# A change to a kernel

A Trainium2 kernel in raw Bass. Each change is traced through the code before it is run; then its result is given, and at the end why.

## The inputs

From the reference program:

~~~python
D_MODEL = 1024
BATCH = 1
SEQ = 512
DEPTH = 2
MIX_W = 768
XATT_HEADS = 4
XATT_DH = 64
XATT_W = XATT_HEADS * XATT_DH
MEM_LEN = 256
CONV_K = 3
ML_HEADS = 6
ML_DH = MIX_W // ML_HEADS
CHUNK = 128
D_IN_CONV = 3 * MIX_W + XATT_W
D_IN_MLSTM = 4 * MIX_W + 2 * ML_HEADS + XATT_W
N_CONV = (DEPTH + 1) // 2
N_MLSTM = DEPTH // 2
N_EXPERTS = 32
N_GROUPS = 8
EXPERTS_PER_GROUP = N_EXPERTS // N_GROUPS
TOP_K = 2
D_FF = 512
MOE_BLOCK = 128
ALPHA = (2.0 * DEPTH) ** 0.25
BETA = (8.0 * DEPTH) ** -0.25
LN_EPS = 1e-5
kernel_name = "hybrid_conv_mlstm_xattn_moe_deepnorm"
_drawn_inputs = setup_inputs
def setup_inputs(seed: int = 0) -> dict:
    key = jax.random.key(seed)
    ks = jax.random.split(key, 20)
    f32 = jnp.float32
    nrm = lambda k, s, sc: jax.random.normal(k, s, f32) * sc
    gate_i = nrm(ks[5], (N_MLSTM, ML_HEADS), 0.1)
    gate_f = jax.random.uniform(ks[6], (N_MLSTM, ML_HEADS), f32, 3.0, 6.0)
    return {
        "x": nrm(ks[0], (BATCH, SEQ, D_MODEL), 1.0),
        "mem": nrm(ks[1], (BATCH, MEM_LEN, D_MODEL), 1.0),
        "conv_w_in": nrm(ks[2], (N_CONV, D_MODEL, D_IN_CONV), D_MODEL ** -0.5),
        "conv_w": nrm(ks[3], (N_CONV, CONV_K, MIX_W), CONV_K ** -0.5),
        "mlstm_w_in": nrm(ks[4], (N_MLSTM, D_MODEL, D_IN_MLSTM), D_MODEL ** -0.5),
        "mlstm_gate_b": jnp.concatenate([gate_i, gate_f], axis=-1),
        "mlstm_norm_g": 1.0 + nrm(ks[7], (N_MLSTM, MIX_W), 0.02),
        "w_kv_mem": nrm(ks[8], (DEPTH, D_MODEL, 2 * XATT_W), D_MODEL ** -0.5),
        "w_out": nrm(ks[9], (DEPTH, MIX_W + XATT_W, D_MODEL), (MIX_W + XATT_W) ** -0.5 * BETA),
        "ln1_g": 1.0 + nrm(ks[10], (DEPTH, D_MODEL), 0.02),
        "ln1_b": nrm(ks[11], (DEPTH, D_MODEL), 0.02),
        "ln2_g": 1.0 + nrm(ks[12], (DEPTH, D_MODEL), 0.02),
        "ln2_b": nrm(ks[13], (DEPTH, D_MODEL), 0.02),
        "router_w": nrm(ks[14], (D_MODEL, N_EXPERTS), D_MODEL ** -0.5),
        "router_b": nrm(ks[15], (N_EXPERTS,), 0.01),
        "w_gate": nrm(ks[16], (DEPTH, N_EXPERTS, D_MODEL, D_FF), D_MODEL ** -0.5),
        "w_up": nrm(ks[17], (DEPTH, N_EXPERTS, D_MODEL, D_FF), D_MODEL ** -0.5),
        "w_down": nrm(ks[18], (DEPTH, N_EXPERTS, D_FF, D_MODEL), D_FF ** -0.5 * BETA),
    }
def setup_inputs(seed=0):
    import zlib
    import numpy as np
    out = dict(_drawn_inputs(seed))
    spreads = {}
    factors = {'mlstm_norm_g': 3.743}
    for name, (base, spread) in spreads.items():
        noise = np.random.default_rng([zlib.crc32(name.encode()), seed]).standard_normal(out[name].shape)
        drawn = base * np.exp(spread * noise) if base else spread * noise
        out[name] = __import__('jax').numpy.asarray(drawn.astype(out[name].dtype))
    for name, factor in factors.items():
        out[name] = (out[name] * factor).astype(out[name].dtype)
    return out
~~~

## The kernel

This version passes the check below. Parts that the changes do not touch are left out, as marked.

~~~python
import concourse.bass as bass
from concourse import mybir
from contextlib import ExitStack
F32 = mybir.dt.float32
BF16 = mybir.dt.bfloat16
I32 = mybir.dt.int32
U32 = mybir.dt.uint32
ALU = mybir.AluOpType
ACT = mybir.ActivationFunctionType
AX = mybir.AxisListType
P = 128
D_MODEL = 1024
SEQ = 512
DEPTH = 2
# ... lines 15 to 19 left out
ML_HEADS = 6
ML_DH = MIX_W // ML_HEADS
CHUNK = 128
N_CHUNKS = SEQ // CHUNK
N_EXPERTS = 32
N_GROUPS = 8
PER_GROUP = N_EXPERTS // N_GROUPS
D_FF = 512
ALPHA = (2.0 * DEPTH) ** 0.25
LN_EPS = 1e-5
TT = SEQ // P
KT = D_MODEL // P
MT = MEM_LEN // P
BLK = 64
# ... lines 34 to 36 left out
BIG = 1e30
class Chain:
# ... lines 39 to 42 left out
    def then(self, ins):
        ins.then_inc(self.sem, 1)
        self.n += 1
        at = self.n if self.turn is None else self.n + self.turn * self.per
        self.eng.wait_ge(self.sem, at)
# ... lines 48 to 53 left out
def build_trunk(nc, x, mem, conv_w_in, conv_w, mlstm_w_in, mlstm_gate_b, mlstm_norm_g, w_kv_mem, w_out,
                ln1_g, ln1_b, ln2_g, ln2_b, router_w, router_b, w_gate, w_up, w_down, out, stop=99):
    ctx = ExitStack()
    with ctx:
        phase_sems = []
        def sb(name, shape, dt=F32, at=ctx):
            return at.enter_context(nc.sbuf_tensor(name, shape, dt))
        def sem(name, at=ctx):
            if at is ctx:
                return ctx.enter_context(nc.semaphore(name))
# ... lines 64 to 71 left out
        x_sb = sb("x_sb", [P, TT, D_MODEL])
        xT = sb("xT", [P, KT, SEQ])
        ident = sb("ident", [P, P])
        future_big = sb("future_big", [P, P])
        before = sb("before", [P, P], BF16)
        ones_bf = sb("ones_bf", [P, P], BF16)
        row_of_block = sb("row_of_block", [P, BLK])
        expert_base = sb("expert_base", [P, N_EXPERTS])
        down_from_32 = sb("down_from_32", [P, N_EXPERTS])
# ... lines 81 to 87 stand in the diff
        conv_taps = sb("conv_taps", [P, 3, MIX_W // P])
        norm_g_sb = sb("norm_g_sb", [P, ML_HEADS])
        gate_bias = sb("gate_bias", [ML_HEADS, 2])
        kmT = sb("kmT", [P, 2, MEM_LEN])
        vm = sb("vm", [P, MT, XATT_W])
        slots = sb("slots", [P, TT, 2], U32)
        gates = sb("gates", [P, TT, 2])
        pos_or_none = sb("pos_or_none", [P, TT, N_EXPERTS])
        block_rows = sb("block_rows", [P, N_EXPERTS], U32)
        gate_of_expert = sb("gate_of_expert", [P, TT, N_EXPERTS])
        most_rows = sb("most_rows", [1, 1], I32)
        bank = [ctx.enter_context(nc.psum_tensor(f"bank{i}", [P, 512], F32)) for i in range(8)]
# ... lines 100 to 106 left out
        dve_chain, act_chain, pool_chain = (Chain(sem(n)) for n in ("dve_chain", "act_chain", "pool_chain"))
# ... lines 108 to 120 left out
        def load_gate_up(eng, l, e, r, done):
            part = ring[:, r * W_EXP:r * W_EXP + 2 * W_MAT].rearrange("p (m h x) -> p m h x", m=2, h=2)
            for m, w in ((0, w_gate), (1, w_up)):
                src = w[l, bass.ds(e, 1)].rearrange("o (h p c) f -> p (o h) (c f)", h=2, p=P)
                eng.dma_start(part[:, m], src).then_inc(done, 16)
        def load_down(eng, l, e, r, done):
            part = ring[:, r * W_EXP + 2 * W_MAT:(r + 1) * W_EXP].rearrange("p (f x) -> p f x", f=2)
            src = w_down[l, bass.ds(e, 1)].rearrange("o (f p c) d -> p (o f) (c d)", f=2, p=P)
            eng.dma_start(part, src).then_inc(done, 16)
        class Attention:
# ... lines 131 to 134 left out
                    sem(f"att_{n}_{tag}", at) for n in ("scored", "maxed", "exped", "normed", "turned", "copied",
                                                        "valued", "out"))
            def pe(self, pe, step, h):
                rows = slice(64 * (h % 2), 64 * (h % 2) + 64)
# ... lines 139 to 163 left out
            def dve(self, dve, step, h):
                if step == "S":
                    dve.wait_ge(self.scored, h + 1)
# ... lines 167 to 173 left out
                    nc.vector.tensor_scalar(self.top[:, 4:8], self.top[:, 0:4], -XATT_DH ** -0.5, None,
                                            ALU.mult).then_inc(self.maxed, 1)
                    dve.wait_ge(self.exped, h + 1)
                    dve_chain.then(nc.vector.reciprocal(self.inv[:, :], self.total[:, :]))
                    nc.vector.tensor_tensor(self.probs[:, :, :], self.probs[:, :, :],
                                            self.inv[:, :].unsqueeze(2).broadcast_to([P, TT, MEM_LEN]),
                                            ALU.mult).then_inc(self.normed, 1)
# ... lines 181 to 186 left out
                else:
                    dve.wait_ge(self.valued, h + 1)
                    rows = slice(64 * (h % 2), 64 * (h % 2) + 64)
                    nc.vector.tensor_copy(headsT[rows, 6 + h // 2, :], bank[5][rows, :]).then_inc(self.out, 1)
            def act(self, act, step, h):
# ... lines 192 to 195 left out
                    act.wait_ge(self.turned, h)
                for t in range(TT):
                    last = nc.scalar.activation(self.probs[:, t, :], bank[6 + t // 2][:, (t % 2) * 256:(t % 2) * 256 + 256],
# ... lines 199 to 217 stand in the diff
            with ph:
                s = lambda n: sem(n, ph)
                slab = [R0[:, i * 6144:(i + 1) * 6144].rearrange("p (k j n) -> p k j n", k=KT, j=3) for i in range(2)]
# ... lines 221 to 226 left out
                kmT0 = sb("kmT0", [P, 2, MEM_LEN], at=ph)
                vm0 = sb("vm0", [P, MT, XATT_W], at=ph)
                qmT = sb("qmT0", [P, 2, SEQ], at=ph)
                cgate = sb("cgate", [P, 2, SEQ], at=ph)
                u = sb("u", [P, 2, SEQ + 2], at=ph)
                cv = sb("cv", [P, 2, SEQ], at=ph)
                vec = (sb("att_top0", [P, 8], at=ph), sb("att_sum0", [P, 4], at=ph), sb("att_inv0", [P, 4], at=ph))
# ... lines 234 to 236 left out
                script = [("tm", g) for g in range(4)] + [("km", 0, 0), ("km", 0, 1), ("vm", 0, 0), ("vm", 0, 1)]
# ... lines 238 to 253 left out
                with nc.Block() as block:
                    @block.gpsimd
                    def _(pool):
# ... lines 257 to 277 left out
                        for j in range(2):
                            half = both_halves[:, j, :].rearrange("p (h r) -> p h r", h=2)
# ... lines 280 to 366 left out
                    def _(act):
                        act_chain.bind(act)
                        groups = n = 0
                        for st in script:
                            kind = st[0]
                            if kind in ("tm", "tx"):
                                act.wait_ge(turned, groups + 1)
                                dst = (memT[:, 2 * st[1]:2 * st[1] + 2, :].rearrange("p k m -> p (k m)")
# ... lines 375 to 379 left out
                            else:
                                if kind in on_act:
                                    act.wait_ge(projected, n + 1)
                                    o = bank[2 + n % UB]
                                    if kind == "km":
                                        dst, o = (kmT0, kmT)[st[1]][:, st[2], :], o[:, 0:256]
                                    elif kind == "vm":
                                        dst, o = (vm0, vm)[st[1]][:, st[2], :], o[:, 0:256]
                                    elif kind == "qm":
                                        dst, o = qmT[:, st[1], :], o[:, :]
                                    else:
                                        dst, o = cgate[:, st[1] % 2, :], o[:, :]
                                        if st[1] >= 2:
                                            act.wait_ge(by_dve, 2 * st[1] - 3)
                                    nc.scalar.copy(dst, o).then_inc(by_act, 1)
                                n += 1
                    @block.vector
                    def _(dve):
# ... lines 398 to 402 left out
                        for st in script:
# ... lines 404 to 406 left out
                            elif kind in ("xin", "bg"):
# ... lines 408 to 410 left out
                                if kind == "xin":
                                    evacuated(dve, n - 1)
                                    ins = nc.vector.tensor_tensor(ub[:, 2:SEQ + 2], cgate[:, f % 2, :], o[:, :], ALU.mult)
                                    ins.then_inc(by_dve, 1)
                                    dve.wait_ge(by_dve, 2 * f + 1)
                                    then(nc.vector.tensor_scalar(cb, ub[:, 0:SEQ], conv_taps[:, 0, f:f + 1], None, ALU.mult))
                                    for j in (1, 2):
                                        then(nc.vector.scalar_tensor_tensor(cb, ub[:, j:SEQ + j], conv_taps[:, j, f:f + 1],
                                                                            cb, ALU.mult, ALU.add))
                                else:
                                    nc.vector.tensor_tensor(headsT[:, f, :], cb, o[:, :], ALU.mult).then_inc(by_dve, 1)
# ... lines 422 to 424 left out
        def out_and_route_phase(l):
            ph = ExitStack()
            ph.callback(end_phase)
# ... lines 428 to 449 stand in the diff
                        for row, dst in ((ln1_g, ln_g), (ln1_b, ln_b)):
                            sp.dma_start(dst[:, :], row[l].unsqueeze(0).broadcast_to([P, D_MODEL])).then_inc(in_ln, 16)
                        for e in (0, 1):
                            load_gate_up(sp, l, e, e, in_gu[l][e])
                            load_down(sp, l, e, e, in_dn[l][e])
                        for t in range(TT):
                            sp.wait_ge(normed, t + 1)
                            sp.dma_start(x1_dram[l].rearrange("(t p h) d -> p t (h d)", t=TT, h=2)[:, t, :],
                                         x_sb[:, t, :]).then_inc(stored, 16)
                        sp.wait_ge(out_done, 2 * TT)
# ... lines 460 to 465 stand in the diff
                        for kind, t in script:
                            if kind == "O":
                                for n in range(2):
                                    if t >= 2:
                                        pe.wait_ge(summed, 2 * (t - 2) + n + 1)
# ... lines 471 to 475 left out
                            elif kind == "T":
                                pe.wait_ge(normed, t + 1)
                                for b in range(2):
                                    if t:
                                        pe.wait_ge(copied, 2 * t - 1 + b)
                                    for j in range(4):
                                        k = 4 * b + j
# ... lines 483 to 489 stand in the diff
                                for k in range(KT):
# ... lines 491 to 512 stand in the diff
                                                    start=True, stop=True)
# ... lines 514 to 522 stand in the diff
                                    nc.scalar.copy(xT[:, 4 * b:4 * b + 4, t * P:(t + 1) * P],
                                                   bank[4 + b][:, :].rearrange("p (k s) -> p k s", k=4)).then_inc(copied, 1)
                            elif kind == "R":
                                act.wait_ge(routed, t + 1)
                                nc.scalar.activation(score[:, t, :], bank[6][:, t * 32:(t + 1) * 32],
                                                     ACT.Sigmoid).then_inc(scored, 1)
                    @block.vector
                    def _(dve):
# ... lines 531 to 616 stand in the diff
            with ph:
                s = lambda n: sem(f"{n}_{l}", ph)
                flat = xT[:, :, :].rearrange("p k s -> p (k s)")
                part = lambda i, n: flat[:, i:i + n]
# ... lines 621 to 623 left out
                hid = [sb(f"hid{i}_{l}", [P, 256], at=ph) for i in range(3)]
                hidT = [sb(f"hidT{i}_{l}", [P, 2, P], at=ph) for i in range(3)]
                y = [sb(f"y{i}_{l}", [P, 512], at=ph) for i in range(3)]
# ... lines 627 to 634 left out
                    def _(sp):
                        def load(e, r):
                            sp.wait_ge(gu_done, e - 2)
                            load_gate_up(sp, l, e, r, in_gu[l][r])
                            sp.wait_ge(y_done, e - 2)
                            load_down(sp, l, e, r, in_dn[l][r])
                        with sp.Fori(0, 9) as i:
                            for r in range(3):
                                load(3 * i + (3 + r), r)
                        load(30, 0)
                        load(31, 1)
                    @block.gpsimd
                    def _(pool):
                        for e in range(N_EXPERTS):
                            if e >= 3:
                                pool.wait_ge(xturned, e - 2)
                            nc.gpsimd.indirect_dma_start(xg[e % 3], None, x1_dram[l],
                                                         bass.IndirectOffsetOnAxis(ap=block_rows[:, e:e + 1], axis=0)
                                                         ).then_inc(gathered[e % 3], 16)
# ... lines 654 to 778 left out
        def later_blocks_phase(l):
            ph = ExitStack()
            ph.callback(end_phase)
            with ph:
# ... lines 783 to 801 left out
                def turns(eng, step, begin=None):
                    top = eng.value_load(most_rows[0:1, 0:1], min_val=0, max_val=SEQ)
# ... lines 804 to 816 left out
                with nc.Block() as block:
                    @block.sync
                    def _(sp):
                        def step(e, n, b):
                            sp.wait_ge(y_done, n + 1)
                            load_gate_up(sp, l, e, 1, in_gu1)
                            load_down(sp, l, e, 1, in_dn1)
                        turns(sp, step)
                    @block.gpsimd
                    def _(pool):
                        def step(e, n, b):
                            pool.wait_ge(xturned, n + 1)
                            pool.wait_ge(code_read, n + 1)
                            nc.gpsimd.tensor_tensor(rows_idx, idx, no_rows, ALU.add).then_inc(indexed, 1)
                            pool.drain()
                            nc.gpsimd.indirect_dma_start(xg, None, x1_dram[l],
                                                         bass.IndirectOffsetOnAxis(ap=rows_idx, axis=0)).then_inc(gathered, 16)
                        turns(pool, step)
# ... lines 835 to 888 left out
                    def _(act):
                        def step(e, n, b):
                            act.wait_ge(gu_done, n + 1)
                            nc.scalar.activation(silu, bank[2][:, 0:256], ACT.Silu).then_inc(activated, 1)
                        turns(act, step)
                    @block.vector
                    def _(dve):
# ... lines 896 to 900 left out
                        def begin(b):
                            V.tensor_scalar(later_rows, later_rows, float(BLK), None, ALU.add).then_inc(moved, 1)
                        def step(e, n, b):
# ... lines 904 to 906 left out
                            V.tensor_tensor(mark, col(pos_or_none), later_rows.unsqueeze(1).broadcast_to([P, TT, BLK]),
                                            ALU.is_equal).then_inc(marked, 1)
                            dve.wait_ge(marked, n + 1)
                            V.tensor_tensor(gated, mark, col(gate_of_expert), ALU.mult).then_inc(gated_half, 1)
                            dve.wait_ge(gated_half, n + 1)
                            V.tensor_scalar(gated2[:, :, 0, :], gated, 1.0 / ALPHA, None, ALU.mult)
                            V.tensor_scalar(gated2[:, :, 1, :], gated, 1.0 / ALPHA, None, ALU.mult).then_inc(gated_ready, 1)
                            dve.wait_ge(coded, n + 1)
                            V.tensor_reduce(code[0:64, :], bank[0][0:64, 0:2], AX.X, ALU.add)
                            V.tensor_reduce(code[64:128, :], bank[1][64:128, 0:2], AX.X, ALU.add).then_inc(code_summed, 1)
                            dve.wait_ge(code_summed, n + 1)
                            V.tensor_tensor(idx, code, half_of_row[:, :], ALU.add).then_inc(code_read, 1)
# ... lines 919 to 923 left out
                            V.tensor_tensor(hid, silu, bank[2][:, 256:512], ALU.mult).then_inc(hid_done, 1)
# ... lines 925 to 928 left out
                            for t in range(TT):
                                dve.wait_ge(combined, 4 * n + t + 2)
                                for m in range(2):
                                    part = x_sb[:, t, 512 * m:512 * m + 512]
                                    last = V.tensor_tensor(part, part, bank[6 + m][:, :], ALU.add)
# ... lines 934 to 936 left out
        def combine_phase(l):
            ph = ExitStack()
            ph.callback(end_phase)
            last_layer = l == DEPTH - 1
            with ph:
                s = lambda n: sem(f"{n}_{l}", ph)
                ln_g, ln_b = sb(f"ln2_g_{l}", [P, D_MODEL], at=ph), sb(f"ln2_b_{l}", [P, D_MODEL], at=ph)
# ... lines 944 to 950 stand in the diff
                        for t in range(TT):
                            for g in range(2):
# ... lines 953 to 958 stand in the diff
                            sp.dma_start(dst[:, :], row[l].unsqueeze(0).broadcast_to([P, D_MODEL])).then_inc(in_ln, 16)
                        if last_layer:
                            for t in range(TT):
                                sp.wait_ge(normed, t + 1)
                                sp.dma_start(out[0].rearrange("(t p) d -> p t d", t=TT)[:, t, :],
                                             x_sb[:, t, :]).then_inc(stored, 16)
                            sp.wait_ge(stored, 16 * TT)
                    @block.vector
                    def _(dve):
                        dve_chain.bind(dve)
                        then = dve_chain.then
                        dve.wait_ge(in_ln, 32)
# ... lines 971 to 980 stand in the diff
                            for t in range(TT):
                                pe.wait_ge(normed, t + 1)
                                for b in range(2):
                                    if t:
                                        pe.wait_ge(copied, 2 * t - 1 + b)
                                    for j in range(4):
                                        k = 4 * b + j
                                        last = nc.tensor.transpose(bank[b][:, j * P:(j + 1) * P],
                                                                   x_sb[:, t, k * P:(k + 1) * P], ident[:, :])
# ... lines 990 to 997 stand in the diff
                                    nc.scalar.copy(xT[:, 4 * b:4 * b + 4, t * P:(t + 1) * P],
                                                   bank[b][:, :].rearrange("p (k s) -> p k s", k=4)).then_inc(copied, 1)
        def mlstm_phase():
# ... lines 1001 to 1003 left out
            with ph:
# ... lines 1005 to 1036 left out
                script = [("gates",), ("qm", 0), ("qm", 1), ("S", 0)]
# ... lines 1038 to 1059 left out
                    def _(pool):
                        pool_chain.bind(pool)
                        then = pool_chain.then
                        then(nc.gpsimd.memset(row_sel[:, :, :], 0.0))
                        then(nc.gpsimd.affine_select(out=row_sel[:, :, :], in_=row_sel[:, :, :], compare_op=ALU.not_equal,
                                                     fill=1.0, base=0, pattern=[[-1, ML_HEADS], [0, P]], channel_multiplier=1))
                        then(nc.gpsimd.memset(v_aug[:, :, :, ML_DH:HD], 1.0))
                        nc.gpsimd.memset(decay_out[:, :], 0.0).then_inc(consts, 1)
                    @block.sync
                    def _(sp):
                        for i, (c, w) in enumerate(slabs):
                            if i >= 3:
                                sp.wait_ge(projected, last_of_slab[i - 3] + 1)
                            sp.dma_start(slab[i % 3][:, :, 0:w], mlstm_w_in[0][:, c:c + w].rearrange("(k p) n -> p k n", p=P)
                                         ).then_inc(in_w[i % 3], 16)
                        sp.dma_start(w_out_sb, w_out[1].rearrange("(k p) n -> p k n", p=P)).then_inc(in_w_out[1], 16)
# ... lines 1076 to 1404 left out
                def _(sp):
                    sp.dma_start(out[0].rearrange("(t p) d -> p t d", t=TT), x_sb[:, :, :]).then_inc(done, 16)
                    sp.wait_ge(done, 16)
# ... lines 1408 to 1439 left out
~~~

## The check

Each version is built for the chip and then run in the instruction-level simulator with its race detector on. The run must end, and the outputs must be finite and agree with the reference within bounds. A version can fail by a data race, a semaphore race, a deadlock, NaN or inf, wrong values, a read of memory that it has not written, or a refusal by the build. The simulator fills memory that was never written with NaN and refuses most reads of bytes that still belong to an earlier tile.

## Change 1, to the kernel above

~~~diff
--- before.py
+++ after.py
@@ -81,7 +81,7 @@
         tok_code = sb("tok_code", [P, TT, 2], BF16)
         half_of_row = sb("half_of_row", [P, 1])
         both_halves = sb("both_halves", [P, 2, P])
-        stats, mv = sb("stats", [P, 2, 6]), sb("mv", [P, 4])
+        stats, mv = sb("stats", [P, TT, 2, 6]), sb("mv", [P, TT, 4])
         eps_col = sb("eps_col", [P, 1])
         router_sb = sb("router_sb", [P, KT, N_EXPERTS])
         router_bias = sb("router_bias", [P, N_EXPERTS])
@@ -199,19 +199,29 @@
                                                 ACT.Exp, bias=self.top[:, 4 + t:5 + t], scale=XATT_DH ** -0.5,
                                                 accum_out=self.total[:, t:t + 1])
                 last.then_inc(self.exped, 1)
-        def layer_norm(dve, t, g_sb, b_sb, stats, mv, var_ready, std_ready, done):
-            dve_chain.then(nc.vector.bn_stats(stats[:, 0, :], x_sb[:, t, 0:512]))
-            dve_chain.then(nc.vector.bn_stats(stats[:, 1, :], x_sb[:, t, 512:1024]))
-            nc.vector.bn_aggr(mv[:, 0:2], stats[:, :, :]).then_inc(var_ready, 1)
+        def layer_norm(dve, t, g_sb, b_sb, var_ready, std_ready, scaled, done):
+            xt, m = x_sb[:, t, :], mv[:, t, :]
+            nc.vector.bn_stats(stats[:, t, 0, :], xt[:, 0:512])
+            dve_chain.then(nc.vector.bn_stats(stats[:, t, 1, :], xt[:, 512:1024]))
+            nc.vector.bn_aggr(m[:, 0:2], stats[:, t, :, :]).then_inc(var_ready, 1)
             dve.wait_ge(std_ready, t + 1)
-            dve_chain.then(nc.vector.reciprocal(mv[:, 2:3], mv[:, 3:4]))
-            dve_chain.then(nc.vector.tensor_scalar(x_sb[:, t, :], x_sb[:, t, :], mv[:, 0:1], mv[:, 2:3],
-                                                   ALU.subtract, ALU.mult))
-            dve_chain.then(nc.vector.tensor_tensor(x_sb[:, t, :], x_sb[:, t, :], g_sb[:, :], ALU.mult))
-            nc.vector.tensor_tensor(x_sb[:, t, :], x_sb[:, t, :], b_sb[:, :], ALU.add).then_inc(done, 1)
-        def std_of_tile(act, t, mv, var_ready, std_ready):
+            dve_chain.then(nc.vector.reciprocal(m[:, 2:3], m[:, 3:4]))
+            dve_chain.then(nc.vector.tensor_scalar(xt, xt, m[:, 0:1], m[:, 2:3], ALU.subtract, ALU.mult))
+            ins = nc.vector.tensor_tensor(xt, xt, g_sb[:, :], ALU.mult)
+            if t < TT - 1:
+                ins.then_inc(scaled, 1)
+            else:
+                dve_chain.then(ins)
+                dve.wait_ge(done, t)
+                nc.vector.tensor_tensor(xt, xt, b_sb[:, :], ALU.add).then_inc(done, 1)
+        def add_biases(pool, b_sb, in_ln, scaled, done):
+            pool.wait_ge(in_ln, 32)
+            for t in range(TT - 1):
+                pool.wait_ge(scaled, t + 1)
+                nc.gpsimd.tensor_tensor(x_sb[:, t, :], x_sb[:, t, :], b_sb[:, :], ALU.add).then_inc(done, 1)
+        def std_of_tile(act, t, var_ready, std_ready):
             act.wait_ge(var_ready, t + 1)
-            nc.scalar.activation(mv[:, 3:4], mv[:, 1:2], ACT.Sqrt, bias=eps_col[:, :]).then_inc(std_ready, 1)
+            nc.scalar.activation(mv[:, t, 3:4], mv[:, t, 1:2], ACT.Sqrt, bias=eps_col[:, :]).then_inc(std_ready, 1)
         def conv_phase():
             ph = ExitStack()
             ph.callback(end_phase)
@@ -428,22 +438,24 @@
             with ph:
                 s = lambda n: sem(f"{n}_{l}", ph)
                 ln_g, ln_b = sb(f"ln1_g_{l}", [P, D_MODEL], at=ph), sb(f"ln1_b_{l}", [P, D_MODEL], at=ph)
-                tmp = lambda n, *d: sb(f"{n}_{l}", [P, TT, *d], at=ph)
-                score, sel, one1, one2, work = (tmp(n, N_EXPERTS) for n in ("score", "sel", "one1", "one2", "work"))
-                hi1, lo1, hi2, lo2, gsum, gwork = (tmp(n, N_GROUPS) for n in ("hi1", "lo1", "hi2", "lo2", "gsum", "gwork"))
-                v1, v2, v3 = tmp("v1", 1), tmp("v2", 1), tmp("v3", 1)
-                slot_f = tmp("slot_f", 2)
+                per_tile = lambda n, *d: sb(f"{n}_{l}", [P, TT, *d], at=ph)
+                once = lambda n, *d: sb(f"{n}_{l}", [P, *d], at=ph)
+                score, one1, one2, gate2 = (per_tile(n, N_EXPERTS) for n in ("score", "one1", "one2", "gate2"))
+                raw_gates, slot_f = per_tile("raw_gates", 2), per_tile("slot_f", 2)
+                sel, work, near = (once(n, N_EXPERTS) for n in ("sel", "work", "near"))
+                hi1, lo1, hi2, lo2, gsum, gwork = (once(n, N_GROUPS) for n in ("hi1", "lo1", "hi2", "lo2", "gsum", "gwork"))
+                top, first, total = once("top", 1), once("first", 1), once("total", 1)
                 taken = sb(f"taken_{l}", [P, TT, N_EXPERTS], BF16, at=ph)
                 idx_f = sb(f"idx_f_{l}", [P, N_EXPERTS // 2], at=ph)
-                onehot = xT[:, :, :].rearrange("p k s -> p (k s)").bitcast(BF16).rearrange(
-                    "p (t e r) -> p t e r", t=TT, e=N_EXPERTS)
+                onehot = sb(f"onehot_{l}", [P, 2, N_EXPERTS, BLK], BF16, at=ph)
                 in_ln, out_done, summed, normed = s("p1_in_ln"), s("p1_out"), s("p1_sum"), s("p1_normed")
                 turned, copied, routed, scored = s("p1_turned"), s("p1_copied"), s("p1_routed"), s("p1_scored")
                 chosen, counted, marked, coded, code_read, spread_out, stored = (
                     s("p1_" + n) for n in ("chosen", "counted", "marked", "coded", "code_read", "spread_out", "stored"))
-                var_ready, std_ready = s("p1_var"), s("p1_std")
-                script = [("O", 0), ("O", 1), ("T", 0), ("O", 2), ("T", 1), ("R", 0), ("O", 3), ("T", 2), ("R", 1),
-                          ("T", 3), ("R", 2), ("R", 3)]
+                var_ready, std_ready, scaled = s("p1_var"), s("p1_std"), s("p1_scaled")
+                script = [("O", 0), ("O", 1), ("T", 0), ("O", 2), ("R", 0), ("T", 1), ("O", 3), ("R", 1), ("P", 0),
+                          ("T", 2), ("R", 2), ("C", 0), ("P", 1), ("T", 3), ("R", 3), ("C", 1), ("P", 2), ("C", 2),
+                          ("P", 3), ("C", 3)]
                 with nc.Block() as block:
                     @block.sync
                     def _(sp):
@@ -460,6 +472,9 @@
                         load_gate_up(sp, l, 2, 2, in_gu[l][2])
                         load_down(sp, l, 2, 2, in_dn[l][2])
                         sp.wait_ge(stored, 16 * TT)
+                    @block.gpsimd
+                    def _(pool):
+                        add_biases(pool, ln_b, in_ln, scaled, normed)
                     @block.tensor
                     def _(pe):
                         pe.wait_ge(in_w_out[l], 16)
@@ -483,7 +498,7 @@
                                         last = nc.tensor.transpose(bank[4 + b][:, j * P:(j + 1) * P],
                                                                    x_sb[:, t, k * P:(k + 1) * P], ident[:, :])
                                     last.then_inc(turned, 1)
-                            else:
+                            elif kind == "R":
                                 pe.wait_ge(copied, 2 * t + 2)
                                 if t:
                                     pe.wait_ge(scored, t)
@@ -491,22 +506,24 @@
                                     last = nc.tensor.matmul(bank[6][:, t * 32:(t + 1) * 32], xT[:, k, t * P:(t + 1) * P],
                                                             router_sb[:, k, :], start=(k == 0), stop=(k == KT - 1))
                                 last.then_inc(routed, 1)
-                        pe.wait_ge(chosen, 1)
-                        for t in range(TT):
-                            for q in range(t + 1):
-                                last = nc.tensor.matmul(bank[7][:, t * 32:(t + 1) * 32], before[:, :] if q == t else ones_bf[:, :],
-                                                        taken[:, q, :], start=(q == 0), stop=(q == t))
-                        for q in range(TT):
-                            last = nc.tensor.matmul(bank[7][:, 128:160], ones_bf[:, :], taken[:, q, :],
-                                                    start=(q == 0), stop=(q == TT - 1))
-                        last.then_inc(counted, 1)
-                        pe.wait_ge(marked, TT)
-                        for pair in range(N_EXPERTS // 2):
-                            for t in range(TT):
-                                last = nc.tensor.matmul(bank[5][:, 2 * pair:2 * pair + 2],
-                                                        onehot[:, t, 2 * pair:2 * pair + 2, :].rearrange("p e r -> p (e r)"),
-                                                        tok_code[:, t, :], start=(t == 0), stop=(t == TT - 1))
-                        last.then_inc(coded, 1)
+                            elif kind == "P":
+                                pe.wait_ge(chosen, t + 1)
+                                pe.wait_ge(summed, TT + t + 1)
+                                for q in range(t + 1):
+                                    last = nc.tensor.matmul(bank[t][:, 0:32], before[:, :] if q == t else ones_bf[:, :],
+                                                            taken[:, q, :], start=(q == 0), stop=(q == t))
+                                if t == TT - 1:
+                                    for q in range(TT):
+                                        last = nc.tensor.matmul(bank[t][:, 32:64], ones_bf[:, :], taken[:, q, :],
+                                                                start=(q == 0), stop=(q == TT - 1))
+                                last.then_inc(counted, 1)
+                            else:
+                                pe.wait_ge(marked, t + 1)
+                                for pair in range(N_EXPERTS // 2):
+                                    last = nc.tensor.matmul(bank[7][:, 8 * pair + 2 * t:8 * pair + 2 * t + 2],
+                                                            onehot[:, t % 2, 2 * pair:2 * pair + 2, :].rearrange("p e r -> p (e r)"),
+                                                            tok_code[:, t, :], start=True, stop=True)
+                                last.then_inc(coded, 1)
                         pe.wait_ge(code_read, 1)
                         for j in range(2):
                             last = nc.tensor.matmul(bank[4][:, 16 * j:16 * j + 16], both_halves[:, j, :], idx_f[:, :],
@@ -514,9 +531,10 @@
                         last.then_inc(spread_out, 1)
                     @block.scalar
                     def _(act):
-                        for kind, t in script:
-                            if kind == "O":
-                                std_of_tile(act, t, mv, var_ready, std_ready)
+                        for kind, t in [("L", 0), ("L", 1), ("T", 0), ("R", 0), ("L", 2), ("T", 1), ("R", 1), ("L", 3),
+                                        ("T", 2), ("R", 2), ("T", 3), ("R", 3)]:
+                            if kind == "L":
+                                std_of_tile(act, t, var_ready, std_ready)
                             elif kind == "T":
                                 for b in range(2):
                                     act.wait_ge(turned, 2 * t + b + 1)
@@ -531,86 +549,91 @@
                         dve_chain.bind(dve)
                         then = dve_chain.then
                         V = nc.vector
-                        dve.wait_ge(in_ln, 32)
-                        for t in range(TT):
+                        order, g_order = down_from_32[:, :], down_from_32[:, 0:N_GROUPS]
+                        def residual_and_norm(t):
                             for n in range(2):
                                 dve.wait_ge(out_done, 2 * t + n + 1)
                                 half = x_sb[:, t, n * 512:(n + 1) * 512]
-                                ins = V.scalar_tensor_tensor(half, half, ALPHA, bank[2 * (t % 2) + n][:, :], ALU.mult, ALU.add)
-                                ins.then_inc(summed, 1)
+                                V.scalar_tensor_tensor(half, half, ALPHA, bank[2 * (t % 2) + n][:, :],
+                                                       ALU.mult, ALU.add).then_inc(summed, 1)
                             dve.wait_ge(summed, 2 * t + 2)
-                            layer_norm(dve, t, ln_g, ln_b, stats, mv, var_ready, std_ready, normed)
-                        over_e = lambda a: a[:, :, 0:1].broadcast_to([P, TT, N_EXPERTS])
-                        over_g = lambda a: a[:, :, :].broadcast_to([P, TT, N_GROUPS])
-                        order = down_from_32[:, :].unsqueeze(1).broadcast_to([P, TT, N_EXPERTS])
-                        g_order = down_from_32[:, 0:N_GROUPS].unsqueeze(1).broadcast_to([P, TT, N_GROUPS])
-                        def first_of_max(values, top, w, o, over, hot):
-                            then(V.tensor_reduce(top[:, :, :], values, AX.X, ALU.max))
-                            then(V.tensor_tensor(w, values, over(top), ALU.is_equal))
-                            then(V.tensor_tensor(w, w, o, ALU.mult))
-                            then(V.tensor_reduce(v3[:, :, :], w, AX.X, ALU.max))
-                            then(V.tensor_tensor(hot, over(v3), o, ALU.is_equal))
-                        dve.wait_ge(scored, TT)
-                        then(V.tensor_tensor(sel[:, :, :], score[:, :, :],
-                                             router_bias[:, :].unsqueeze(1).broadcast_to([P, TT, N_EXPERTS]), ALU.add))
-                        m = sel[:, :, :].rearrange("p t (g j) -> p t g j", j=PER_GROUP)
-                        V.tensor_tensor(hi1[:, :, :], m[:, :, :, 0], m[:, :, :, 1], ALU.max)
-                        V.tensor_tensor(lo1[:, :, :], m[:, :, :, 0], m[:, :, :, 1], ALU.min)
-                        V.tensor_tensor(hi2[:, :, :], m[:, :, :, 2], m[:, :, :, 3], ALU.max)
-                        then(V.tensor_tensor(lo2[:, :, :], m[:, :, :, 2], m[:, :, :, 3], ALU.min))
-                        then(V.tensor_tensor(gsum[:, :, :], hi1[:, :, :], hi2[:, :, :], ALU.max))
-                        then(V.tensor_tensor(hi1[:, :, :], hi1[:, :, :], hi2[:, :, :], ALU.min))
-                        then(V.tensor_tensor(lo1[:, :, :], lo1[:, :, :], lo2[:, :, :], ALU.max))
-                        then(V.tensor_tensor(hi1[:, :, :], hi1[:, :, :], lo1[:, :, :], ALU.max))
-                        then(V.tensor_tensor(gsum[:, :, :], gsum[:, :, :], hi1[:, :, :], ALU.add))
-                        first_of_max(gsum[:, :, :], v1, gwork[:, :, :], g_order, over_g, hi2[:, :, :])
-                        then(V.tensor_scalar(lo2[:, :, :], hi2[:, :, :], BIG, -BIG, ALU.mult, ALU.add))
-                        spread = lambda a: a[:, :, :].unsqueeze(3).broadcast_to([P, TT, N_GROUPS, PER_GROUP])
-                        then(V.tensor_tensor(m, m, spread(hi2), ALU.mult))
-                        then(V.tensor_tensor(m, m, spread(lo2), ALU.add))
-                        first_of_max(sel[:, :, :], v1, work[:, :, :], order, over_e, one1[:, :, :])
-                        then(V.scalar_tensor_tensor(sel[:, :, :], one1[:, :, :], -BIG, sel[:, :, :], ALU.mult, ALU.add))
-                        first_of_max(sel[:, :, :], v1, work[:, :, :], order, over_e, one2[:, :, :])
-                        V.tensor_tensor(taken[:, :, :], one1[:, :, :], one2[:, :, :], ALU.add).then_inc(chosen, 1)
-                        for one, g in ((one1, 0), (one2, 1)):
-                            then(V.tensor_tensor(work[:, :, :], score[:, :, :], one[:, :, :], ALU.mult))
-                            then(V.tensor_reduce(gates[:, :, g:g + 1], work[:, :, :], AX.X, ALU.add))
-                        then(V.tensor_tensor(v1[:, :, :], gates[:, :, 0:1], gates[:, :, 1:2], ALU.add))
-                        then(V.reciprocal(v2[:, :, :], v1[:, :, :]))
-                        then(V.tensor_tensor(gates[:, :, :], gates[:, :, :], v2[:, :, :].broadcast_to([P, TT, 2]), ALU.mult))
-                        dve.wait_ge(counted, 1)
-                        pos = bank[7][:, 0:128].rearrange("p (t e) -> p t e", t=TT)
-                        then(V.scalar_tensor_tensor(pos_or_none[:, :, :], pos, 1.0, taken[:, :, :], ALU.add, ALU.mult))
-                        then(V.tensor_scalar(pos_or_none[:, :, :], pos_or_none[:, :, :], -1.0, None, ALU.add))
-                        for t in range(TT):
-                            V.tensor_tensor(onehot[:, t, :, :], pos_or_none[:, t, :].unsqueeze(2).broadcast_to([P, N_EXPERTS, BLK]),
+                            layer_norm(dve, t, ln_g, ln_b, var_ready, std_ready, scaled, normed)
+                        def first_of_max(values, w, o, hot):
+                            then(V.tensor_reduce(top[:, :], values, AX.X, ALU.max))
+                            then(V.scalar_tensor_tensor(w, values, top[:, :], o, ALU.is_equal, ALU.mult))
+                            then(V.tensor_reduce(first[:, :], w, AX.X, ALU.max))
+                            then(V.tensor_scalar(hot, o, first[:, :], None, ALU.is_equal))
+                        def dot(a, b, total):
+                            then(V.tensor_tensor_reduce(out=work[:, :], in0=a, in1=b, scale=1.0, scalar=0.0,
+                                                        op0=ALU.mult, op1=ALU.add, accum_out=total))
+                        def choose(t):
+                            dve.wait_ge(scored, t + 1)
+                            then(V.tensor_tensor(sel[:, :], score[:, t, :], router_bias[:, :], ALU.add))
+                            m = sel[:, :].rearrange("p (g j) -> p g j", j=PER_GROUP)
+                            V.tensor_tensor(hi1[:, :], m[:, :, 0], m[:, :, 1], ALU.max)
+                            V.tensor_tensor(lo1[:, :], m[:, :, 0], m[:, :, 1], ALU.min)
+                            V.tensor_tensor(hi2[:, :], m[:, :, 2], m[:, :, 3], ALU.max)
+                            then(V.tensor_tensor(lo2[:, :], m[:, :, 2], m[:, :, 3], ALU.min))
+                            V.tensor_tensor(gsum[:, :], hi1[:, :], hi2[:, :], ALU.max)
+                            then(V.tensor_tensor(gwork[:, :], hi1[:, :], hi2[:, :], ALU.min))
+                            then(V.tensor_tensor(lo2[:, :], lo1[:, :], lo2[:, :], ALU.max))
+                            then(V.tensor_tensor(gwork[:, :], gwork[:, :], lo2[:, :], ALU.max))
+                            then(V.tensor_tensor(gsum[:, :], gsum[:, :], gwork[:, :], ALU.add))
+                            first_of_max(gsum[:, :], gwork[:, :], g_order, hi2[:, :])
+                            then(V.tensor_scalar(lo2[:, :], hi2[:, :], BIG, -BIG, ALU.mult, ALU.add))
+                            spread = lambda a: a[:, :].unsqueeze(2).broadcast_to([P, N_GROUPS, PER_GROUP])
+                            then(V.tensor_tensor(m, m, spread(hi2), ALU.mult))
+                            then(V.tensor_tensor(m, m, spread(lo2), ALU.add))
+                            first_of_max(sel[:, :], work[:, :], order, one1[:, t, :])
+                            then(V.scalar_tensor_tensor(sel[:, :], one1[:, t, :], -BIG, sel[:, :], ALU.mult, ALU.add))
+                            first_of_max(sel[:, :], work[:, :], order, one2[:, t, :])
+                            V.tensor_tensor(taken[:, t, :], one1[:, t, :], one2[:, t, :], ALU.add).then_inc(chosen, 1)
+                            for one, g in ((one1, 0), (one2, 1)):
+                                dot(score[:, t, :], one[:, t, :], raw_gates[:, t, g:g + 1])
+                            then(V.tensor_tensor(total[:, :], raw_gates[:, t, 0:1], raw_gates[:, t, 1:2], ALU.add))
+                            then(V.reciprocal(total[:, :], total[:, :]))
+                            then(V.tensor_scalar(raw_gates[:, t, :], raw_gates[:, t, :], total[:, :], None, ALU.mult))
+                            V.tensor_scalar(gate2[:, t, :], one2[:, t, :], raw_gates[:, t, 1:2], None, ALU.mult)
+                            then(V.tensor_scalar(gate_of_expert[:, t, :], one1[:, t, :], raw_gates[:, t, 0:1], None, ALU.mult))
+                        def place(t):
+                            dve.wait_ge(counted, t + 1)
+                            pos = bank[t][:, 0:32]
+                            then(V.scalar_tensor_tensor(pos_or_none[:, t, :], pos, 1.0, taken[:, t, :], ALU.add, ALU.mult))
+                            then(V.tensor_scalar(pos_or_none[:, t, :], pos_or_none[:, t, :], -1.0, None, ALU.add))
+                            if t >= 2:
+                                dve.wait_ge(coded, t - 1)
+                            V.tensor_tensor(onehot[:, t % 2, :, :], pos_or_none[:, t, :].unsqueeze(2).broadcast_to([P, N_EXPERTS, BLK]),
                                             row_of_block[:, :].unsqueeze(1).broadcast_to([P, N_EXPERTS, BLK]),
                                             ALU.is_equal).then_inc(marked, 1)
-                        then(V.tensor_reduce(v1[:, 0, :], bank[7][:, 128:160], AX.X, ALU.max))
-                        then(V.tensor_copy(most_rows[0:1, 0:1], v1[0:1, 0, :]))
-                        then(V.scalar_tensor_tensor(sel[:, :, :], pos, float(BLK - 1),
-                                                    expert_base[:, :].unsqueeze(1).broadcast_to([P, TT, N_EXPERTS]),
-                                                    ALU.min, ALU.add))
-                        for one, g in ((one1, 0), (one2, 1)):
-                            then(V.tensor_tensor(work[:, :, :], sel[:, :, :], one[:, :, :], ALU.mult))
-                            then(V.tensor_reduce(slot_f[:, :, g:g + 1], work[:, :, :], AX.X, ALU.add))
-                        then(V.tensor_copy(slots[:, :, :], slot_f[:, :, :]))
-                        V.tensor_scalar(sel[:, :, :], pos, float(BLK), None, ALU.is_lt)
-                        for one, g in ((one1, 0), (one2, 1)):
-                            gate = gates[:, :, g:g + 1]
-                            dst = gate_of_expert if g == 0 else score
-                            then(V.tensor_tensor(dst[:, :, :], one[:, :, :], over_e(gate), ALU.mult))
-                            then(V.tensor_tensor(work[:, :, :], dst[:, :, :], sel[:, :, :], ALU.mult))
-                            then(V.tensor_reduce(gate, work[:, :, :], AX.X, ALU.add))
-                        then(V.tensor_tensor(gate_of_expert[:, :, :], gate_of_expert[:, :, :], score[:, :, :], ALU.add))
-                        dve.wait_ge(coded, 1)
-                        V.tensor_reduce(idx_f[:, :], bank[5][:, 0:32].rearrange("p (e c) -> p e c", c=2),
+                            then(V.scalar_tensor_tensor(sel[:, :], pos, float(BLK - 1), expert_base[:, :], ALU.min, ALU.add))
+                            then(V.tensor_scalar(near[:, :], pos, float(BLK), None, ALU.is_lt))
+                            for one, g in ((one1, 0), (one2, 1)):
+                                dot(sel[:, :], one[:, t, :], slot_f[:, t, g:g + 1])
+                                dot(near[:, :], (gate_of_expert, gate2)[g][:, t, :], gates[:, t, g:g + 1])
+                            then(V.tensor_copy(slots[:, t, :], slot_f[:, t, :]))
+                            then(V.tensor_tensor(gate_of_expert[:, t, :], gate_of_expert[:, t, :], gate2[:, t, :], ALU.add))
+                        dve.wait_ge(in_ln, 32)
+                        residual_and_norm(0)
+                        residual_and_norm(1)
+                        choose(0)
+                        residual_and_norm(2)
+                        choose(1)
+                        place(0)
+                        residual_and_norm(3)
+                        choose(2)
+                        place(1)
+                        choose(3)
+                        place(2)
+                        place(3)
+                        then(V.tensor_reduce(total[:, :], bank[3][:, 32:64], AX.X, ALU.max))
+                        then(V.tensor_copy(most_rows[0:1, 0:1], total[0:1, :]))
+                        dve.wait_ge(coded, TT)
+                        V.tensor_reduce(idx_f[:, :], bank[7][:, 0:128].rearrange("p (e c) -> p e c", c=2 * TT),
                                         AX.X, ALU.add).then_inc(code_read, 1)
                         dve.wait_ge(spread_out, 1)
                         then(V.tensor_scalar(block_rows[:, :].rearrange("p (e j) -> p j e", j=2),
                                              bank[4][:, 0:32].rearrange("p (j e) -> p j e", j=2),
                                              half_of_row[:, :], None, ALU.add))
-                return
         def expert_phase(l):
             ph = ExitStack()
             ph.callback(end_phase)
@@ -944,7 +967,7 @@
                 rows = R1[:, 0:8192].rearrange("p (i d) -> p i d", i=8)
                 in_ln, normed, turned, copied, stored = (s("p3_" + n) for n in ("in_ln", "normed", "turned", "copied", "stored"))
                 fetched = [s(f"p3_fetched{t}") for t in range(TT)]
-                var_ready, std_ready = s("p3_var"), s("p3_std")
+                var_ready, std_ready, scaled, first_gated = s("p3_var"), s("p3_std"), s("p3_scaled"), s("p3_first")
                 with nc.Block() as block:
                     @block.gpsimd
                     def _(pool):
@@ -953,6 +976,7 @@
                                 nc.gpsimd.indirect_dma_start(rows[:, 2 * t + g, :], None, y_dram[l],
                                                              bass.IndirectOffsetOnAxis(ap=slots[:, t, g:g + 1], axis=0)
                                                              ).then_inc(fetched[t], 16)
+                        add_biases(pool, ln_b, in_ln, scaled, normed)
                     @block.sync
                     def _(sp):
                         for row, dst in ((ln2_g, ln_g), (ln2_b, ln_b)):
@@ -971,10 +995,10 @@
                         for t in range(TT):
                             dve.wait_ge(fetched[t], 32)
                             xt, a, b = x_sb[:, t, :], rows[:, 2 * t, :], rows[:, 2 * t + 1, :]
-                            then(nc.vector.tensor_scalar(a, a, gates[:, t, 0:1], None, ALU.mult))
+                            dve.wait_ge(first_gated, t + 1)
                             then(nc.vector.scalar_tensor_tensor(a, b, gates[:, t, 1:2], a, ALU.mult, ALU.add))
                             then(nc.vector.scalar_tensor_tensor(xt, xt, ALPHA, a, ALU.mult, ALU.add))
-                            layer_norm(dve, t, ln_g, ln_b, stats, mv, var_ready, std_ready, normed)
+                            layer_norm(dve, t, ln_g, ln_b, var_ready, std_ready, scaled, normed)
                     if not last_layer:
                         @block.tensor
                         def _(pe):
@@ -990,8 +1014,14 @@
                                     last.then_inc(turned, 1)
                     @block.scalar
                     def _(act):
+                        def gate_first(t):
+                            act.wait_ge(fetched[t], 32)
+                            nc.scalar.mul(rows[:, 2 * t, :], rows[:, 2 * t, :], gates[:, t, 0:1]).then_inc(first_gated, 1)
+                        gate_first(0)
                         for t in range(TT):
-                            std_of_tile(act, t, mv, var_ready, std_ready)
+                            if t + 1 < TT:
+                                gate_first(t + 1)
+                            std_of_tile(act, t, var_ready, std_ready)
                             if not last_layer:
                                 for b in range(2):
                                     act.wait_ge(turned, 2 * t + b + 1)
~~~

### Trace

1. The hunks in order.
- `stats` becomes `[P, TT, 2, 6]` and `mv` becomes `[P, TT, 4]`.
- `layer_norm` gives tiles 0–2's bias add to Pool through `scaled`. Tile 3's stays on DVE. `std_of_tile` indexes `mv` by tile.
- Phase 1 storage: per-tile `score, one1, one2, gate2, raw_gates, slot_f`, single scratch, a separate `onehot` with two slots, a new script.
- Pool gets `add_biases`.
- PE: `P` writes `bank[t]`, `C` writes `bank[7]` without accumulation.
- ACT gets its own order list. DVE routes tile by tile.
- Combine: semaphores `scaled` and `first_gated`, Pool bias adds, ACT gating of `rows[:, 2t]`.

2. Layer norm order for tile t. The two `bn_stats` write separate slices, and the chain wait sits on the second. Could the first be unfinished when `bn_aggr` reads? VectorE is a strict FIFO in the Trainium skill (the TensorE page). The VectorE page adds that one intervening DVE op, or a semaphore, removes the stale read; here there are both. `bn_aggr` goes through `var_ready`, ACT's Sqrt and `std_ready` before `reciprocal`, so `m[:, 0:1]` is also settled for `tensor_scalar`. The multiply by `g_sb` carries `scaled`, and Pool waits `scaled >= t + 1`. Closed.

3. `normed` now has two incrementing engines. Pool makes values 1, 2 and 3, each tied to `scaled` 1, 2 and 3. At t = 3, DVE executes `dve.wait_ge(done, t)` with t = 3 before its add raises the value to 4. Can DVE's increment satisfy a wait meant for tile 2? No: it is issued only once the count is 3. The PE and SP waits `normed >= t + 1` therefore each have one possible satisfier. Pool also waits `in_ln >= 32`, the full count of two DMAs, before reading `b_sb`.

4. The phase-1 waits, run by hand.
- DVE order: N0, N1, choose0, N2, choose1, place0, N3, choose2, place1, choose3, place2, place3.
- PE order: O0 O1 T0 O2 R0 T1 O3 R1 P0 T2 R2 C0 P1 T3 R3 C1 P2 C2 P3 C3.
- ACT order: L0 L1 T0 R0 L2 T1 R1 L3 T2 R2 T3 R3.

choose0 needs `scored` 1. PE's R0 needs `copied` 2, and ACT reaches T0 after L1, which needs only N1 (`out_done` 4). It runs. ACT L2 needs `var_ready` 3 from N2, which follows choose0 and uses O2, already ahead of R0. Then ACT T1 gives `copied` 4, R1 gives `scored` 2, and choose1 goes on.

5. The middle and the end. place0 needs `counted` 1. P0 needs `chosen` 1 and `summed` 5, which is N2's first half, already done. T2 needs `normed` 3, from N2 and Pool. R2 needs `copied` 6, so ACT must pass L3, so N3 must start. N3 follows place0 and needs O3, which was issued before P0. It runs. choose2 then gets `scored` 3; C0 has `marked` 1, P1 has `chosen` 2 and `summed` 6. R3 needs `copied` 8, then choose3 gets `scored` 4. place2 waits `counted` 3 and `coded` 1; P2 precedes C2, and C0 is past. place3 waits `counted` 4 and `coded` 2; P3 needs `chosen` 4, already given by choose3, and C2 needs `marked` 3 from place2. C3 follows. No cycle.

6. PSUM banks. Does P overwrite an O result still unread? O of tile t uses banks `2 * (t % 2) + n`. Last uses are bank 0 with `summed` 5, bank 1 with 6, bank 2 with 7, bank 3 with 8. `pe.wait_ge(summed, TT + t + 1)` gives exactly 5, 6, 7, 8. After `counted` t + 1 nothing writes bank t again; the totals in `bank[3][:, 32:64]` are written before the `counted` 4 increment. place2 may read bank 2 while P3 writes bank 3, which are different banks. This closes for P.

7. `bank[7]` receives columns `8 * pair + 2 * t`, two each: pair 0 tile 0 is 0–1, pair 15 tile 3 is 126–127. Every matmul has `start=True`. The PSUM page says this clears bits over the bank, not data, so earlier columns survive and none accumulates. DVE reads 0:128 only after `coded` 4, as 16 groups of 8, which sums the four tiles and both code columns as the former two-column reduction did. The former accumulation moves into the reduction, with the same sum.

8. Bank 4 for the spread matmuls: ACT's last copy from it is counted in `copied` 8, which PE awaited at R3. Bank 6: R waits `scored >= t`, so ACT's read of the previous tile is over. Closed.

9. `onehot` is `[P, 2, 32, 64]` BF16. place2 reuses slot 0 after `coded` 1, place3 slot 1 after `coded` 2. Both slots are fully written by place0 and place1 before C0 and C1 read them. No stale or unwritten read.

10. Space, as far as printed: `onehot` costs 8192 bytes and the two LN rows another 8192. The four 32-wide per-tile buffers cost 2048, small scratch about 1000. The old temporaries freed about 3400. The definitions of `ring`, `R0` and `headsT` are left out, so the total cannot be formed. If three 48 KiB expert slots also hold `headsT` and `w_out`, then 147456 + 32768 for `x_sb` and `xT`, about 9924 of listed constants and about 19400 for this phase make about 209550, below about 212800. Conv and mLSTM gain only 192 bytes. A small refusal risk remains.

11. Routing arithmetic. `first_of_max` makes `(values == top) * o`, takes the maximum, then `o == first`, as before. Top two of four: gsum = max(hi1, hi2), gwork = max(min(hi1, hi2), max(lo1, lo2)), which is the same selection. `gate2` stays separate until place, where `dot(near, ...)` uses each expert's gate, and the sum is formed afterwards. `near` is pos < 64, the former `sel`. `slot_f` uses min(pos, 63) + base. Values unchanged.

12. Operands of the new ops. Each `scalar_tensor_tensor` in place has one PSUM tensor, `pos`, plus SBUF `taken` or `expert_base`, within the one-PSUM-input rule. `tensor_tensor_reduce` takes fp32 tensors, writes fp32 `work` and a [P, 1] accumulator, and every `dot` is followed by a chain wait. Its builder signature is unseen, and the Trainium skill does not list it. Pool's operands are all SBUF, so its lack of a PSUM port is irrelevant.

13. Chained scratch across calls: could place0 overwrite `sel` under choose1? choose1 ends on a chained `gate_of_expert` write, and every read of `sel` precedes it in the FIFO. `raw_gates`, `gate2` and `one2` are written before place(t). `gates[:, t]` is written by both dots before combine reads it.

14. Combine. ACT runs gate_first(0), gate_first(1), std0, copies, gate_first(2), and so on. DVE waits `fetched[t] >= 32` and `first_gated >= t + 1` before reading `a`, so ACT's in-place scaling is ordered. At t = 2 DVE needs `first_gated` 3, which ACT reaches after tile 1's std and before std2; tile 0's and tile 1's copies need `normed` 1 and 2, which Pool supplies from scales already done. No cycle. `nc.scalar.mul` with `gates[:, t, 0:1]` is a [128, 1] scale, which the ScalarE page allows as a pointer operand.

15. No fault survives. The riskiest new access is P's write over the O banks, closed by `pe.wait_ge(summed, TT + t + 1)`. After it comes the shared `normed`, closed by `dve.wait_ge(done, t)`. Residual doubt is a build refusal over space or over `tensor_tensor_reduce`. The forecast is a pass.

Verdict before the run: it passes the check (chance of passing: 83 in 100).

### Result

The version passed the check.

## Why change 1 passed

A near version deadlocked:

~~~text
DeadlockException: Deadlock detected!
simulate(): machine quiescent with 30 timeline(s) still parked — deadlock:
  core 0 I-1061: parked on SemWait { wait: SyncWait { sync_type: semaphore, id: 142, ant_name: Some("p1_var_0"), wait_mode: sem_ge_imm, wait_value: Some(3), wait_reg: None }, receive_overhead_ns: 8 }
  core 0 I-1118: parked on SemWait { wait: SyncWait { sync_type: semaphore, id: 134, ant_name: Some("p1_scored_0"), wait_mode: sem_ge_imm, wait_value: Some(1), wait_reg: None }, receive_overhead_ns: 7 }
[cut]
~~~

From that version to this one:

~~~diff
--- before.py
+++ after.py
@@ -532,6 +532,7 @@
                     @block.scalar
                     def _(act):
-                        for kind, t in script:
-                            if kind == "O":
+                        for kind, t in [("L", 0), ("L", 1), ("T", 0), ("R", 0), ("L", 2), ("T", 1), ("R", 1), ("L", 3),
+                                        ("T", 2), ("R", 2), ("T", 3), ("R", 3)]:
+                            if kind == "L":
                                 std_of_tile(act, t, var_ready, std_ready)
                             elif kind == "T":
~~~

The version could most easily have broken where ACT's order meets DVE's new interleaving. DVE runs `choose(0)` before `residual_and_norm(2)`, so it parks at `dve.wait_ge(scored, t + 1)` until ACT has done the first Sigmoid. ACT's list keeps this safe by putting `("R", 0)` before `("L", 2)`.

The near version walked `script` on ACT, where `("O", 2)` stands before `("R", 0)` and meant `std_of_tile`. ACT then waited for `var_ready` 3, which only `residual_and_norm(2)` gives, while DVE stood in front of it waiting for `scored` 1. The message shows both ends: I-1061 on `p1_var_0` with value 3 and I-1118 on `p1_scored_0` with value 1. The engines are likely ACT and DVE, as the message does not name them.

In the kernel before the change ACT also walked `script` with `if kind == "O":`. It was protected there because DVE waited for `scored` only after all four layer norms, at `dve.wait_ge(scored, TT)`.

The rule comes from the code and the message: each engine takes its stream in order, so a wait must not stand ahead of the increment on which its own release depends.

On a chip. No chip run of this version is shown, and a pass in the simulator leaves that open.

The trace in hindsight. The forecast was right. Step 4 decided it: it set out ACT's own list and ran R0 ahead of L2, the order that the near version lacked.

Step 14 is false in "which ACT reaches after tile 1's std and before std2". `gate_first(t + 1)` precedes `std_of_tile` in each trip, so `first_gated` 3 comes in trip t = 1, after tile 0's std and copies and before tile 1's std. For the same reason only tile 0's copies come before it, not tile 1's. The absence of a cycle still holds.

Step 10's total rested on left-out buffer definitions, and step 12 on an unseen signature. The passing build settles the space doubt and the doubt over `tensor_tensor_reduce`.

To carry over. When one engine's routing is interleaved tile by tile with its norms, write out every other engine's instruction list and check that no wait for a later tile stands ahead of the increment that the interleaved engine needs first.
